# A change to a kernel

A Trainium2 kernel in raw Bass. Each change is traced through the code before it is run; then its result is given, and at the end why.

## The inputs

From the reference program:

~~~python
D_MODEL = 1024
BATCH = 1
SEQ = 512
DEPTH = 1
HEAD_DIM = 64
N_META = 16
BLOCK = 128
NEG_INF = -1e30
SWA_WINDOW = 128
SWA_Q_HEADS = 8
SWA_KV_HEADS = 2
SWA_GROUP = SWA_Q_HEADS // SWA_KV_HEADS
FOX_HEADS = 8
LRU_WIDTH = D_MODEL // 2
LRU_BLOCKS = 8
LRU_BLOCK_DIM = LRU_WIDTH // LRU_BLOCKS
CONV_WIDTH = 4
LRU_C = 8.0
REL_BUCKETS = 32
REL_MAX_DIST = 128
D_FF = ((-(-8 * D_MODEL // 3)) + 255) // 256 * 256
N_BRANCH = 3
SPLIT_SIZES = (
    SWA_Q_HEADS * HEAD_DIM,
    SWA_KV_HEADS * HEAD_DIM,
    SWA_KV_HEADS * HEAD_DIM,
    FOX_HEADS * HEAD_DIM,
    FOX_HEADS * HEAD_DIM,
    FOX_HEADS * HEAD_DIM,
    FOX_HEADS,
    LRU_WIDTH,
    LRU_WIDTH,
    N_BRANCH * D_MODEL,
)
IN_COLS = sum(SPLIT_SIZES)
M_HEADS = 4
M_HEAD_DIM = 128
M_WIDTH = M_HEADS * M_HEAD_DIM
CHUNK = 64
D_HEADS = 4
D_HEAD_DIM = 64
D_V_DIM = 2 * D_HEAD_DIM
D_WIDTH = D_HEADS * D_V_DIM
ROPE_THETA = 500000.0
ROPE_DIM = D_HEAD_DIM // 4
Q_BLOCK = 128
N_GROUPS = 4
TOP_K = 2
EPS = 1e-6
def setup_inputs(seed=0):
    out = dict(first_inputs(seed))
    for name, value in second_inputs(seed + 1).items():
        if name != "x":
            out[name + "_2"] = value
    return out
def setup_inputs(seed=0):
    import zlib
    import numpy as np
    out = dict(_drawn_inputs(seed))
    spreads = {}
    factors = {'norm_mix': 3.549,
     'swa_sinks': 64.0,
     'lru_b_r': 8.0,
     'lru_b_i': 8.0,
     'norm1_w_2': 4.739,
     'b_igate_2': 193.353,
     'conv_b_2': 52.608,
     'mlstm_norm_w_2': 18.208,
     'q_norm_w_2': 7.626,
     'k_norm_w_2': 8.0,
     'lam_q1_2': 50.616,
     'lam_k1_2': 50.544,
     'lam_q2_2': 8.0,
     'lam_k2_2': 6.194,
     'subln_w_2': 16.701,
     'b_rg_2': 20.962,
     'b_re_2': 26.088,
     'norm2_w_2': 4.766}
    for name, (base, spread) in spreads.items():
        noise = np.random.default_rng([zlib.crc32(name.encode()), seed]).standard_normal(out[name].shape)
        drawn = base * np.exp(spread * noise) if base else spread * noise
        out[name] = __import__('jax').numpy.asarray(drawn.astype(out[name].dtype))
    for name, factor in factors.items():
        out[name] = (out[name] * factor).astype(out[name].dtype)
    return out
~~~

## The kernel

This version passes the check below. Parts that the changes do not touch are left out, as marked.

~~~python
from contextlib import ExitStack
import numpy as np
import concourse.bass as bass
from concourse import mybir
F32 = mybir.dt.float32
F32R = mybir.dt.float32r
BF16 = mybir.dt.bfloat16
I32 = mybir.dt.int32
U32 = mybir.dt.uint32
ALU = mybir.AluOpType
ACT = mybir.ActivationFunctionType
AX_X = mybir.AxisListType.X
P = 128
D = 1024
KC = D // P
S = 512
M = 16
T = S + M
NB = S // P
DH = 64
W1 = 512
C1 = W1 // P
# ... lines 23 to 30 left out
NE = 32
NG = 4
EPG = NE // NG
DE = 256
LOST = -1e30
CAP = P // 2
NOV = (2 * S - 1) // (CAP + 1)
BASE = NE // 2 + 1
NPAIR = BASE + NOV - 2
SLOTS = 6
NOBODY = 8191.0
# ... lines 42 to 48 stand in the diff
    CO[_k] = _at
    _at += _w
CTOT = _at
def constants():
# ... lines 53 to 66 left out
    c[:32, CO["onehot"]:CO["onehot"] + SKEW] = (bucket[None] == np.arange(32)[:, None]) & inside
    freq = np.float32(500000.0) ** (-np.arange(0, 16, 2, dtype=np.float32) / np.float32(16))
# ... lines 69 to 75 stand in the diff
ROWS_B = [("b_ada_2", 48), ("norm1_w_2", 8), ("conv_w_2", 32), ("conv_b_2", 8), ("mlstm_norm_w_2", 4),
          ("subln_w_2", 1), ("norm2_w_2", 8), ("c_2", 8), ("q_norm_w_2", 1), ("k_norm_w_2", 1)]
def column_of():
    at, col = 0, {}
    for rows, start in ((ROWS_A, 0), (ROWS_B, P)):
        at = start
# ... lines 82 to 89 left out
    def __call__(self, ins, k=1):
# ... lines 91 to 98 left out
    def slab(name, kind, outs, banks=4):
# ... lines 100 to 171 left out
SLABS, GROUPS, BANK = plan_dense()
SLAB_OF = {s["name"]: s for s in SLABS}
# ... lines 174 to 197 left out
MIX_FLOW = flow_of(("yc", 0), ("gate", 2, 1, 1))
# ... lines 199 to 202 left out
MIX_AT = 8
# ... lines 204 to 247 left out
        before = {}
# ... lines 249 to 252 left out
    for chain, events in CHAINS.items():
# ... lines 254 to 258 left out
CHAINS = dict(
# ... lines 260 to 262 left out
               ("xtm_copied", 8), ("h2t_copied", 4), ("choice_exp", 1), ("g2_even", 1), ("y1_scaled", 4)],
# ... lines 264 to 275 stand in the diff
)
SHARED = shared_events()
def build_program(nc, a, out):
    ctx = ExitStack()
    with ctx:
        sems, shared = {}, dict(SHARED)
        def S_(name):
            name = shared.get(name, (name, 0))[0]
            if name not in sems:
                sems[name] = ctx.enter_context(nc.semaphore(name))
            return sems[name]
        def when(name, value):
            return S_(name), shared.get(name, (name, 0))[1] + value
        base = (nc.sbuf_base + 63) // 64 * 64
        KB = 1024
        def at(name, kb, shape, dt=F32):
            return nc.alloc_sbuf_tensor_at(name, [P] + list(shape), dt, offset=int(base + kb * KB))[:]
# ... lines 293 to 295 left out
        small = at("small", 7.0, [256])
# ... lines 297 to 303 left out
        rb = at("rb", 9.0, [36])
        stat = at("stat", 9.25, [64])
# ... lines 306 to 308 left out
        AH, AL = AHt[:, :, M:], ALt[:, :, M:]
# ... lines 310 to 319 left out
        QO = at("QO", W0, [3, C1, S])
        kf = at("kf", W0 + 24, [C1, T])
        OLs = [at(f"OL{b}", W0 + 8 * b, [C1, S], F32R) for b in range(3)]
# ... lines 323 to 338 left out
        merged = at("merged", Z0 + 26.75, [KC, S])
        OH = at("OH", Z0 + 42.75, [C1, S], F32R)
# ... lines 341 to 383 left out
        AT = at("AT", 20, [2, 2 * P])
# ... lines 385 to 391 stand in the diff
        T0 = 26
        R0 = 99
        lg = at("lg", T0 + 2, [NB, NG + NE])
        em = at("em", T0 + 2.75, [NB, NE])
# ... lines 396 to 407 stand in the diff
        later = at("later", R0 + 10.75, [NE])
        gd = at("gd", R0 + 10.875, [NB, NG])
        ge = at("ge", R0 + 10.9375, [NB, NG])
        gc = at("gc", R0 + 11, [NB, NG])
        gh = at("gh", R0 + 11.0625, [NB, NG])
        eover = at("eover", R0 + 11.125, [NOV + 1], I32)
# ... lines 414 to 421 stand in the diff
        def K(name, w=None):
# ... lines 423 to 428 stand in the diff
            return pcol[:, COL[name] + c:COL[name] + c + n]
        h2_dram = nc.dram_tensor("h2_rows", (S, D), F32, kind="Internal").ap()
# ... lines 431 to 517 left out
        shift1, scale1, gate1, shift2, scale2, gate2 = (mod[:, 8 * i:8 * i + 8] for i in range(6))
# ... lines 519 to 521 left out
        steps = []
# ... lines 523 to 527 left out
        for k, w in enumerate(steps):
            w["done"] = sum(x["last"] for x in steps[:k])
# ... lines 530 to 535 stand in the diff
            if b == 1:
                return (g1a if c % 4 < 2 else g1b)[:, c % 2, :]
            return g2a[:, c, :] if c < 2 else g2b[:, c - 2, :] if c < 6 else g1a[:, c - 6, :]
        def merged2(c):
            return (merged2a if c < 4 else merged2b)[:, c % 4, :]
# ... lines 541 to 605 left out
        choice_gap, choice_exp, weight1, weight2 = (r4[:, n, :] for n in (0, 1, 2, 3))
# ... lines 607 to 610 left out
        def _(sp):
# ... lines 612 to 617 left out
            for s in SLABS:
# ... lines 619 to 639 left out
                if s["name"] == ("wo2", 2):
                    sp.wait_ge(*when("m2_lo", KC))
# ... lines 642 to 644 left out
                if s["name"] == ("qf", 0):
                    sp.wait_ge(*when("skew_written", 16))
                    lines = skew[P - 1:P - 1 + P * (8 * SKEW - 1)].rearrange("(p n) -> p n", p=P)
                    for h in range(8):
# ... lines 649 to 654 stand in the diff
            sp.wait_ge(*when("overflow_ready", 1))
# ... lines 656 to 658 left out
            with sp.If(more_tiles(sp)):
# ... lines 660 to 662 left out
                for n in range(2):
                    sp.wait_ge(*when(f"y_stored{n}", 16 * len(range(n, NPAIR, 2))))
# ... lines 665 to 669 left out
            for t in range(NB):
                sp.wait_ge(*when("out_ready", t + 1))
                sp.dma_start(out[0, P * t:P * t + P, :], xtm[:, t, :]).then_inc(S_("out_stored"), 16)
            sp.wait_ge(*when("out_stored", 16 * NB))
        @block.gpsimd
        def _(pool):
# ... lines 676 to 691 left out
                                    pattern=[[1, P]], channel_multiplier=-1).then_inc(S_("pool_set"), 1)
# ... lines 693 to 707 stand in the diff
                pool.indirect_dma_start(out=Xg[:, t % 2, :], out_offset=None, in_=h2_dram,
                                        in_offset=bass.IndirectOffsetOnAxis(ap=tok[:, 0, t:t + 1], axis=0),
                                        bounds_check=S - 1, oob_is_err=False).then_inc(S_(f"xg_landed{t % 2}"), 16)
            def scatter(t):
                pool.wait_ge(*when("y_even", t + 1))
                pool.wait_ge(*when("y_odd", t + 1))
                pool.indirect_dma_start(out=y_dram, out_offset=bass.IndirectOffsetOnAxis(ap=tok[:, 1, t:t + 1], axis=0),
                                        in_=Yt[:, t % 2, :], in_offset=None,
# ... lines 716 to 724 stand in the diff
# ... lines 725 to 734 left out
        eps = small[:, 255:256]
        @block.scalar
        def _(act):
            chain = Count(S_("act_chain"))
            def link(ins):
                chain(ins)
                act.wait_ge(chain.sem, chain.n)
# ... lines 742 to 790 left out
            nc.scalar.activation(small[:, 36:40], small[:, 32:36], ACT.Exp, scale=-1.0).then_inc(S_("lam_exp"), 1)
            def copy_out(g, dst, src, scale=1.0, func=ACT.Copy):
                nc.scalar.activation(dst, src, func, scale=scale).then_inc(S_(f"bank_free{BANK[g][0]}"), 1)
            def lru_gates(c):
# ... lines 795 to 800 left out
                nc.scalar.activation(la[:, c, :], r, ACT.Exp, scale=ls, bias=ls).then_inc(S_("act_chain"), 1)
                chain.n += 1
                nc.scalar.activation(r, r, ACT.Tanh, scale=ls, bias=ls).then_inc(S_("lru_tanh"), 1)
            def cum_copy(h):
# ... lines 805 to 807 left out
# ... lines 808 to 813 stand in the diff
# ... lines 814 to 823 left out
                if at_ in qk_at and steps[qk_at[at_]]["end"]:
                    for n in (at_, at_ + 1):
# ... lines 826 to 831 left out
                        if parts[n]["kind"] == "swa":
                            h = parts[n]["h"]
                            nc.scalar.activation(stat[:, 24 + n % 4:25 + n % 4], sinkb[:, h:h + 1], ACT.Exp, bias=peak
                                                 ).then_inc(S_("swa_sink"), 1)
# ... lines 836 to 841 stand in the diff
# ... lines 842 to 849 left out
            def root(tag, dst, src):
                act.wait_ge(*when(tag + "_ms", 1))
                nc.scalar.activation(dst, src, ACT.Sqrt).then_inc(S_(tag + "_root"), 1)
            def norm_split(tag, shift):
                o = 52 if tag == "n_one" else 44
                root(tag, stat[:, o:o + 4], stat[:, o - 4:o])
                for n in range(KC):
                    act.wait_ge(*when(tag + "_normed", n + 1))
                    if shift is None:
                        ins = nc.scalar.activation(AH[:, n, :], nout[:, n % 2, :], ACT.Copy)
# ... lines 860 to 877 stand in the diff
# ... lines 878 to 885 left out
            def gates_sums():
                act.wait_ge(*when("if_g", 1))
                link(nc.scalar.activation(ifr[0:4, 4, :], bank(6)[0:4], ACT.Copy))
                nc.scalar.activation(ifr[0:4, 2, :], bank(7)[0:4], ACT.Copy).then_inc(S_("if_g4"), 1)
            def gates_guard():
                act.wait_ge(*when("if_guard", 1))
                link(nc.scalar.activation(ifr[0:4, 6, :], ifr[0:4, 6, :], ACT.Exp))
                act.wait_ge(*when("if_cols", 1))
                nc.scalar.activation(small[:, 80:96], bank(5, 16), ACT.Copy).then_inc(S_("if_ready"), 1)
# ... lines 895 to 939 left out
            def mix2_piece(at_):
# ... lines 941 to 967 left out
                if at_ == DN_SPREAD + 2:
                    done = SLAB_OF[("branch2", 0, 1)]["outs"][-1]
                    split_outputs2(1, qkd[:, 0], [("df_normed", C1), ("dense_ready", GROUPS[done] + 1), ("m2_ol", 1)])
# ... lines 971 to 976 stand in the diff
                    for c in range(C1):
                        act.wait_ge(*when("lru_ratio", c + 1))
                        nc.scalar.activation(xc[:, c, :], xc[:, c, :], ACT.Sqrt).then_inc(S_("lru_sqrt"), 1)
                if name == ("ffg", 0):
                    norm_split("n_ffn", None)
                if name == ("if", 0):
# ... lines 983 to 985 left out
                    act.wait_ge(*when("lam_sums", 2))
# ... lines 987 to 999 stand in the diff
                    if k in ("vf", "vm", "vd", "branch", "branch2", "wo", "wo2", "ffo", "ffu", "qm", "km") or g[0] == "va":
# ... lines 1001 to 1058 left out
            def rows_copy(c):
                act.wait_ge(*when("x_major", c + 1))
                nc.scalar.activation(xtm[:, :, P * c:P * c + P], bank(6 + c % 2).rearrange("p (t n) -> p t n", t=NB), ACT.Copy
                                     ).then_inc(S_("xtm_copied"), 1)
            def end(s):
# ... lines 1064 to 1067 left out
                if k == "ffu":
                    for c in (2 * name[1], 2 * name[1] + 1):
                        freed(act, ("ffu", c))
                        nc.scalar.activation(FH[:, c, :], ftmp[:, c % 2, :], ACT.Copy).then_inc(S_("f_hi"), 1)
                if k in ("wo", "wo2"):
                    tag = "n_ffn" if k == "wo" else "n_two"
                    for c in (2 * name[1], 2 * name[1] + 1):
                        freed(act, (k, c))
                        if k == "wo2" and c >= 4:
# ... lines 1077 to 1084 stand in the diff
                        c = 2 * name[1] + c + (C1 if k == "km" else 0)
# ... lines 1086 to 1091 left out
                if name == ("km", 0):
                    act.wait_ge(*when("angles", 1))
                    nc.scalar.activation(sin, ang[:, 0, :], ACT.Sin).then_inc(S_("sincos"), 1)
                    nc.scalar.activation(cos, ang[:, 1, :], ACT.Sin).then_inc(S_("sincos"), 1)
            for s in W_SLABS:
# ... lines 1097 to 1120 left out
                elif not any(f[0][0]["h"] <= s["h"] <= f[-1][0]["h"] for f in (MIX_FLOW, FLOW2)):
                    begin(s)
# ... lines 1123 to 1135 stand in the diff
            act.wait_ge(*when("group_gap", 1))
# ... lines 1137 to 1139 left out
            act.wait_ge(*when("choice_gap", 1))
            nc.scalar.activation(choice_exp, choice_gap, ACT.Exp).then_inc(S_("choice_exp"), 1)
            act.wait_ge(*when("g2_mm", 1))
            nc.scalar.activation(g2row[:, 0:512], bank(2), ACT.Copy).then_inc(S_("g2_even"), 1)
# ... lines 1144 to 1183 left out
        def _(dve):
            V = nc.vector
            chain = Count(S_("dve_chain"))
            def link(ins):
                chain(ins)
                dve.wait_ge(chain.sem, chain.n)
# ... lines 1190 to 1256 left out
                V.scalar_tensor_tensor(stage[:, h, :], bank(6 + h % 2, SKEW), -1.0, K("dist_mask"), ALU.mult, ALU.add
                                       ).then_inc(S_("stage_ready"), 1)
# ... lines 1259 to 1357 left out
                V.tensor_tensor(ifr[0:4, 6, :], ifr[0:4, 2, :], ifr[0:4, 5, :], ALU.subtract).then_inc(S_("if_guard"), 1)
                V.tensor_scalar(ifr[0:4, 5, :], ifr[0:4, 5, :], -1.0, None, ALU.mult).then_inc(S_("if_negm"), 1)
# ... lines 1360 to 1394 left out
                V.tensor_tensor(qkm[:, 0, h, :], bank(4), d, ALU.mult).then_inc(S_("ml_h"), 1)
# ... lines 1396 to 1411 left out
                V.tensor_tensor(x, x, t, ALU.add).then_inc(S_("qk_roped"), 1)
# ... lines 1413 to 1483 left out
            def angles():
# ... lines 1485 to 1492 left out
                for i, quarter in ((0, 0.0), (1, 0.25)):
# ... lines 1494 to 1508 left out
                    else:
                        ins.then_inc(S_("angles"), 1)
# ... lines 1511 to 1517 stand in the diff
                if weigh and parts[n]["end"]:
# ... lines 1519 to 1531 left out
                if not weigh:
# ... lines 1533 to 1539 left out
                    for m in (n, n + 1):
# ... lines 1541 to 1546 left out
                        V.tensor_tensor_reduce(Sb[:, m % 4, 0:u["L"]], bank(2 + m % 3, u["L"]), u["bias"], 1.0, start, ALU.add, ALU.min,
                                               stat[:, 16 + m % 4:17 + m % 4]).then_inc(S_("mix_scored"), 1)
            def ada_sums(s):
                dve.wait_ge(*when(*landed[s["n"]]))
                i = s["a"]
                if i >= 2:
                    dve.wait_ge(*when("ada_used", i - 1))
# ... lines 1554 to 1561 left out
            def routing_numbers():
                link(V.tensor_scalar(later, K("expert"), -1000.0, None, ALU.add))
                link(V.tensor_tensor_scan(iota, ones, ones, -1.0, ALU.mult, ALU.add))
                link(V.tensor_scalar(thr[:, 0, :], iota[:, 1:8], float(CAP), 0.5, ALU.mult, ALU.add))
# ... lines 1566 to 1578 stand in the diff
                dve.wait_ge(*when("ada_used", 24))
# ... lines 1580 to 1584 left out
                V.tensor_tensor(small[0:DH, 68:70], small[0:DH, 64:68:2], small[0:DH, 65:68:2], ALU.mult).then_inc(S_("lam_prod"), 1)
# ... lines 1586 to 1594 stand in the diff
            def begin(s, split=True):
                name = s["name"]
                k = name[0]
                after = SLABS[s["n"] + 1:s["n"] + 2]
# ... lines 1599 to 1604 stand in the diff
                    norm_apply("n_ffn", hT, col("norm_ffn", 0, 8), True)
                if name == ("ffo", 0):
                    modulation()
                if name == ("if", 0):
# ... lines 1609 to 1611 left out
                    link(V.tensor_tensor(nlam, small[:, 71:72], small[:, 70:71], ALU.subtract))
# ... lines 1613 to 1631 stand in the diff
            def evacuate(s, gs):
                k = s["name"][0]
                for g in gs:
                    if k == "branch":
# ... lines 1636 to 1641 left out
                        if b:
                            freed(dve, g)
                            merged_at(dve, "m1", KC * (b - 1) + c)
                            V.tensor_tensor(merged[:, c, :], merged[:, c, :], tile, ALU.add).then_inc(S_("m1_merged"), 1)
                    elif k == "branch2":
# ... lines 1647 to 1652 left out
                        if b:
                            freed(dve, g)
                            merged_at(dve, "m2", c)
                            V.tensor_tensor(merged2(c), merged2(c), tile, ALU.add).then_inc(S_("m2_merged"), 1)
                    elif k in ("wo", "wo2", "ffo"):
                        src = ready(g)
                        n = g[1]
                        if k == "wo2":
                            ins = V.scalar_tensor_tensor(hT[:, n, :], src, gate1[:, n:n + 1], hT[:, n, :], ALU.mult, ALU.add)
# ... lines 1662 to 1669 stand in the diff
                        gg = ("ffg", c)
# ... lines 1671 to 1696 left out
            def end(s):
# ... lines 1698 to 1730 left out
# ... lines 1731 to 1736 stand in the diff
# ... lines 1737 to 1793 left out
            V.tensor_tensor(gd, gl, gmax.unsqueeze(2).to_broadcast([P, NB, NG]), ALU.subtract).then_inc(S_("group_gap"), 1)
# ... lines 1795 to 1797 left out
            link(V.tensor_scalar(gc, gh, -1.0, -LOST, ALU.add, ALU.mult))
# ... lines 1799 to 1805 stand in the diff
# ... lines 1806 to 1842 left out
            V.tensor_tensor(inrow, iota.unsqueeze(1).to_broadcast([P, 2 * NB, P]), row.unsqueeze(2).to_broadcast([P, 2 * NB, P]),
# ... lines 1844 to 1854 stand in the diff
# ... lines 1855 to 1857 left out
# ... lines 1858 to 1865 stand in the diff
# ... lines 1866 to 1907 left out
        def _(pe):
# ... lines 1909 to 1918 left out
            def pieces(s):
# ... lines 1920 to 1936 left out
                for j, g in enumerate(s["outs"]):
# ... lines 1938 to 1950 left out
                    for c in range(nk):
                        first, last = c == 0, c == nk - 1
# ... lines 1953 to 1998 left out
# ... lines 1999 to 2009 stand in the diff
# ... lines 2010 to 2014 left out
                if c == KC - 1:
                    ins.then_inc(S_("router_mm"), 1)
# ... lines 2017 to 2021 left out
            def ada_columns(i):
# ... lines 2023 to 2025 left out
                ins.then_inc(S_("ada_used"), 1)
            def gates_rows():
# ... lines 2028 to 2031 left out
                MM(bank(7)[0:4], ident[f8, 4:8], ifr[f8, 3, :], start=True, stop=True).then_inc(S_("if_g"), 1)
            def gates_columns():
# ... lines 2034 to 2036 left out
                ins.then_inc(S_("if_cols"), 1)
            def ml_spread(h):
# ... lines 2039 to 2044 stand in the diff
                MM(bank(6), sel, ifr[0:4, 5, :], start=True, stop=True).then_inc(S_("ml_bc"), 1)
            def ml_guard(h):
                pe.wait_ge(*(when("ml_h", h) if h else when("gs_rows", 1)))
# ... lines 2048 to 2086 left out
            def qk_swap(c):
# ... lines 2088 to 2272 left out
            def begin(s):
# ... lines 2274 to 2280 left out
                if name == ("if", 0):
# ... lines 2282 to 2295 left out
                    for j in range(2):
                        MM(bank(6, 1, j), small[0:DH, 68 + j:69 + j].to_broadcast([DH, P]), ones[0:DH, 0:1],
                           start=True, stop=True).then_inc(S_("lam_sums"), 1)
# ... lines 2299 to 2301 left out
            def end(s):
# ... lines 2303 to 2310 left out
                if name == ("km", 0):
                    pe.wait_ge(*when("gain_two", 1))
# ... lines 2313 to 2318 stand in the diff
                if name == ("xc", 0):
# ... lines 2320 to 2338 left out
            for s in SLABS:
# ... lines 2340 to 2352 left out
                elif s["name"] == MIX_FLOW[0][0]["name"]:
                    for at_, (s, nth, done, last) in enumerate(MIX_FLOW):
# ... lines 2355 to 2362 left out
                        next(piece)
# ... lines 2364 to 2370 stand in the diff
                        if nth == 0:
# ... lines 2372 to 2379 left out
                elif not any(f[0][0]["h"] <= s["h"] <= f[-1][0]["h"] for f in FLOWS):
                    begin(s)
# ... lines 2382 to 2389 stand in the diff
                                rows_of(2 * i - 1)
# ... lines 2391 to 2394 left out
            for b in (2, 3):
                pe.wait_ge(*when(f"bank_free{b}", max(BANK[g][1] + 1 for g in GROUPS if BANK[g][0] == b)))
# ... lines 2397 to 2400 left out
            pe.wait_ge(*when("spots_ready", 1))
# ... lines 2402 to 2476 left out
~~~

## The check

Each version is built for the chip and then run in the instruction-level simulator with its race detector on. The run must end, and the outputs must be finite and agree with the reference within bounds. A version can fail by a data race, a semaphore race, a deadlock, NaN or inf, wrong values, a read of memory that it has not written, or a refusal by the build. The simulator fills memory that was never written with NaN and refuses most reads of bytes that still belong to an earlier tile.

## Change 1, to the kernel above

~~~diff
--- before.py
+++ after.py
@@ -42,7 +42,7 @@
 QA, KA, VA, QF, KF, VF, FL, XC, YC, GT = 0, 512, 640, 768, 1280, 1792, 2304, 2312, 2824, 3336
 QM, KM, VM, OM, IF, QD, KD, VD, GM, GD = 0, 512, 1024, 1536, 2048, 2056, 2568, 3080, 3592, 4616
 CW = dict(ident=P, halves=P, rope_swap=P, dist_mask=SKEW, inv_freq=1, onehot=SKEW, strict=P, expert=NE,
-          token=NB)
+          ids=4 * NB)
 CO = {}
 _at = 0
 for _k, _w in CW.items():
@@ -69,7 +69,8 @@
     c[:, CO["inv_freq"]] = np.where(r % DH < 16, freq[r % 8], 0.0)
     c[:, CO["strict"]:CO["strict"] + P] = r[:, None] < r[None, :]
     c[:, CO["expert"]:CO["expert"] + NE] = np.arange(NE)
-    c[:, CO["token"]:CO["token"] + NB] = np.arange(NB) * P + r[:, None]
+    ids = np.arange(2)[:, None, None] + 2 * (np.arange(NB)[None, :, None] * P + r[None, None, :]) + 1
+    c[:, CO["ids"]:CO["ids"] + 4 * NB] = np.stack([ids // 32, ids % 32], axis=2).reshape(4 * NB, P).T
     return c
 ROWS_A = [("norm_mix", 8), ("conv_w", 16), ("conv_b", 4), ("lru_b_r", 4), ("lru_b_i", 4), ("lru_lambda", 4),
           ("norm_ffn", 8), ("norm_final", 8)]
@@ -264,12 +265,12 @@
     dve_steps=[("xs_ready", 5), ("cols", 1), ("ul_ready", 8), ("um_ready", 1), ("uml_ready", 1),
                ("lam_abs", 1), ("lru_cols", 1), ("cols_b", 1), ("stage_ready", 8), ("conv_ready", 4), ("cum_ready", 2), ("lru_psum_read", 4), ("lru_scanned", 4), ("lru_done", 4),
                ("ada_summed", 24), ("mod_ready", 1), ("lam_prod", 2), ("h_final", 8), ("if_cum", 1),
-               ("if_guard", 1), ("if_negm", 1), ("angles", 1), ("ml_h", 4), ("ml_gated", 4), ("qk_roped", 8), ("df_normed", 4),
-               ("router_scaled", 1), ("group_gap", 1), ("choice_gap", 1), ("choices", 1), ("spots_ready", 1),
+               ("if_guard", 1), ("if_negm", 1), ("angles", 1), ("router_scaled", 1), ("ml_h", 4), ("ml_gated", 4), ("qk_roped", 8), ("df_normed", 4),
+               ("group_gap", 1), ("choice_gap", 1), ("choices", 1), ("spots_ready", 1),
                ("overflow_ready", 1), ("tokens_ready", 1), ("choice_weights", 1), ("g2_odd", 1), ("out_ready", 4)],
     pe_steps=[("col_mm", 1), ("us_ready", 8), ("um_mm", 1), ("col_b_mm", 1), ("dist_mm", 8),
               ("lru_mm", 4), ("cum_rows", 8), ("ada_used", 24),
-              ("ffo_used", 10), ("lam_sums", 2), ("if_g", 1), ("if_cols", 1), ("qk_swap", 8), ("router_mm", 1),
+              ("ffo_used", 10), ("lam_sums", 2), ("if_g", 1), ("if_cols", 1), ("qk_swap", 8),
               ("x_major", 8), ("g2_mm", 1), ("spots_used", 1)],
     sp_moves=[("skew_written", 16), ("sbias_landed", 128), ("out_stored", 64)],
     pool_moves=[("bd_landed", 64), ("pos_landed", 16), ("gs_written", 32), ("gs_landed", 32)],
@@ -385,7 +386,7 @@
         g2row = at("g2row", 22, [D])
         Xg = at("Xg", 26, [2, D])
         xtm = at("xtm", 111.8125, [NB, D])
-        h2t = at("h2t", 127.8125, [2, D])
+        h2t = [at(f"h2t{t}", kb, [D]) for t, kb in enumerate((127.8125, 131.8125, 10, 14))]
         Yt = at("Yt", 127.8125, [2, D])
         iota = at("iota", 110.8125, [P])
         yg = at("yg", 159.8125, [NB, 2 * D])
@@ -396,12 +397,12 @@
         cnd = at("cnd", T0 + 3.25, [NB, NE])
         ohs = at("ohs", T0 + 3.75, [2, NB, NE])
         both = at("both", T0 + 4.75, [NB, NE])
-        inrow = at("inrow", T0, [2 * NB, P])
-        inpair = at("inpair", T0 + 4, [2 * NB, 2, NPAIR])
+        inrow = at("inrow", T0, [2 * NB, P], BF16)
+        inpair = at("inpair", T0 + 4, [2 * NB, 2, NPAIR], BF16)
+        here = at("here", T0 + 5, [2 * NB, NPAIR])
         prod = at("prod", T0 + 6, [2, NB, NE])
         steps7 = at("steps7", T0 + 7, [NE, 7])
         ovm = at("ovm", T0 + 6, [NOV, NE])
-        wr = at("wr", R0 + 8, [KC, NG + NE])
         eN = at("eN", R0 + 9.25, [4, NE])
         r4 = at("r4", R0 + 9.75, [32, NB])
         r8 = at("r8", R0 + 10.25, [16, 2, NB])
@@ -414,8 +415,8 @@
         tok = at("tok", R0 + 11.25, [2, NPAIR], U32)
         thr = at("thr", R0 + 11.5, [2, 7])
         places = at("places", R0 + 11.5625, [2, NE])
-        ids = at("ids", 111.3125, [2 * NB, 2])
-        gaps = at("gaps", 111.375, [2, NPAIR])
+        gaps = at("gaps", 111.375, [NPAIR])
+        spot = at("spot", 111.5, [NPAIR])
         psum = ctx.enter_context(nc.psum_tensor("psum", [P, 8 * 512], F32))[:]
         def bank(b, n=512, at_=0):
             return psum[:, 512 * b + at_:512 * b + at_ + n]
@@ -423,6 +424,8 @@
             return cst[:, CO[name]:CO[name] + (w or CW[name])]
         ident = K("ident")
         wsq = small[:, 208:224].rearrange("p (n j) -> p n j", j=2)
+        ids = K("ids").rearrange("p (n j) -> p n j", j=2)
+        wr = K("dist_mask", KC * (NG + NE)).rearrange("p (k n) -> p k n", k=KC)
         ada_acc = [K("dist_mask", 256), K("onehot", 256)]
         vfm = [K("dist_mask", 256), K("onehot", 256)]
         def col(name, c=0, n=1):
@@ -530,6 +533,8 @@
         MIX_PIECES = steps[-1]["pv"] + 1
         assert len(MIX_FLOW) >= MIX_AT + MIX_PIECES and len(DIST_FLOW) >= 4
         FOX_OUT = steps[N_FOX // 2 - 1]["pv"] + 2
+        SWA_OUT = [w["pv"] for w in steps if w["last"]][-2] + 2
+        assert MIX_AT + SWA_OUT > max(n for n, f in enumerate(MIX_FLOW) if f[0]["name"] == ("branch", 1, 1)) + 1
         def gate_tile(b, c):
             if b == 0:
                 return merged[:, c, :]
@@ -649,6 +654,7 @@
                         sp.dma_start(sbias[:, h, :], lines[:, SKEW * h:SKEW * h + BAND]).then_inc(S_("sbias_landed"), 16)
             sp.wait_ge(*when("dense_ready", len(GROUPS)))
             load_expert(sp, 1, 1, NE // 2 + 1)
+            sp.wait_ge(*when("h2_stored", 16 * NB))
             load_expert(sp, 2, 0, 2)
             sp.wait_ge(*when("n_two_summed", KC))
             load_expert(sp, 2, 1, NE // 2 + 2)
@@ -693,15 +699,15 @@
             for n in range(KC):
                 freed(pool, ("ffo", n))
             pool.dma_start(posi, a["positions_2"][0].partition_broadcast(P)).then_inc(S_("pos_landed"), 16)
+            pool.wait_ge(*when("ada_used", 24))
+            for w, c0, n in ((a["w_rg_2"], 0, NG), (a["w_re_2"], NG, NE)):
+                pool.dma_start(wr[:, :, c0:c0 + n], w[0].rearrange("(k p) n -> p k n", p=P)).then_inc(S_("router_landed"), 16)
             pool.wait_ge(*when("gs_rows", 1))
             for n in range(2):
                 pool.dma_start(gs_dram[n].rearrange("(c p) -> c p", p=P), gsT[0:KC, P * n:P * n + P]).then_inc(S_("gs_written"), 16)
             pool.wait_ge(*when("gs_written", 32))
             for n, x in enumerate((gain8, shift8)):
                 pool.dma_start(x, gs_dram[n].rearrange("(p k) -> p k", p=P)).then_inc(S_("gs_landed"), 16)
-            pool.wait_ge(*when("m2_lo", KC))
-            for w, c0, n in ((a["w_rg_2"], 0, NG), (a["w_re_2"], NG, NE)):
-                pool.dma_start(wr[:, :, c0:c0 + n], w[0].rearrange("(k p) n -> p k n", p=P)).then_inc(S_("router_landed"), 16)
             def gather(t):
                 if t >= 2:
                     pool.wait_ge(*when("tx_done", t - 1))
@@ -716,9 +722,8 @@
                                         bounds_check=2 * S - 1, oob_is_err=False).then_inc(S_(f"y_stored{t % 2}"), 16)
             for t in range(NB):
                 pool.wait_ge(*when("h2t_copied", t + 1))
-                pool.dma_start(h2_dram[P * t:P * t + P, :], h2t[:, t % 2, :]).then_inc(S_(f"h2_stored{t % 2}"), 16)
-            for n in range(2):
-                pool.wait_ge(*when(f"h2_stored{n}", 16 * len(range(n, NB, 2))))
+                pool.dma_start(h2_dram[P * t:P * t + P, :], h2t[t]).then_inc(S_("h2_stored"), 16)
+            pool.wait_ge(*when("h2_stored", 16 * NB))
             pool.wait_ge(*when("tokens_ready", 1))
             gather(0)
             gather(1)
@@ -808,6 +813,9 @@
                 nc.scalar.activation(cbias[:, h, :], psum[:, 2048 + 1024 * (h % 2):2048 + 1024 * (h % 2) + T], ACT.Copy
                                      ).then_inc(S_("cum_copied"), 1)
             def mix_piece(at_):
+                if at_ == SWA_OUT:
+                    done = SLAB_OF[("branch", 1, 1)]["outs"][-1]
+                    split_outputs(2, QO[:, 0], [("mix_out", 7), ("dense_ready", GROUPS[done] + 1), ("m1_ol", 2 * C1)], C1 - 1)
                 if at_ == FOX_OUT:
                     split_outputs(1, QO[:, 1], [("mix_out", 4), ("dense_ready", GROUPS[SLAB_OF[("branch", 0, 1)]["outs"][-1]] + 1),
                                                 ("m1_ol", C1)])
@@ -836,6 +844,9 @@
                 if at_ in pv_at and steps[pv_at[at_]]["last"]:
                     w = steps[pv_at[at_]]
                     act.wait_ge(*when("mix_pv", pv_at[at_] + 1))
+                    if w is steps[-1]:
+                        nc.scalar.activation(OH[:, C1 - 1, :], bank(7), ACT.Copy).then_inc(S_("m1_oh"), 1)
+                        return
                     nc.scalar.activation(QO[:, 1 if w["kind"] == "fox" else 0, w["pair"], :], bank(7), ACT.Copy
                                          ).then_inc(S_("mix_out"), 1)
             def norm_squares(tag, src, stored):
@@ -860,18 +871,18 @@
                     else:
                         ins = nc.scalar.activation(AH[:, n, :], nout[:, n % 2, :], ACT.Identity, bias=shift[:, n:n + 1])
                     ins.then_inc(S_(tag + "_hi"), 1)
-            def split_outputs(b, src, needs):
+            def split_outputs(b, src, needs, chunks=C1):
                 for sem_name, value in needs:
                     act.wait_ge(*when(sem_name, value))
-                for c in range(C1):
+                for c in range(chunks):
                     nc.scalar.activation(OH[:, c, :], src[:, c, :], ACT.Copy).then_inc(S_("m1_oh"), 1)
             def split_outputs2(b, src, needs):
                 for sem_name, value in needs:
                     act.wait_ge(*when(sem_name, value))
                 nc.scalar.activation(OH2, src, ACT.Copy).then_inc(S_("m2_oh"), 1)
-            def split_merged(tag, src, last_gate):
+            def split_merged(tag, src, last_gate, n0):
                 act.wait_ge(*when("dense_ready", GROUPS[SLAB_OF[last_gate]["outs"][-1]] + 1))
-                for n in range(KC):
+                for n in range(n0, n0 + 4):
                     merged_at(act, tag, (2 if tag == "m1" else 1) * KC + n)
                     nc.scalar.activation(AH[:, n, :], src(n), ACT.Copy, scale=0.5).then_inc(S_(tag + "_hi"), 1)
             def gates_rows():
@@ -971,6 +982,13 @@
             def begin(s, split=True):
                 name = s["name"]
                 k = name[0]
+                if name in (("branch", 2, 1), ("wo", 0)):
+                    split_merged("m1", lambda n: merged[:, n, :], ("gate", 2, 1, 1), 4 if k == "wo" else 0)
+                if name in (("branch2", 1, 1), ("wo2", 0)):
+                    split_merged("m2", merged2, ("gate2", 1, 1, 1), 4 if k == "wo2" else 0)
+                if name == ("wo2", 0):
+                    nc.scalar.activation(small[:, 244:245], eps, ACT.Sqrt).then_inc(S_("act_chain"), 1)
+                    chain.n += 1
                 if split:
                     feed(s["h"] + 1)
                 if name == ("qf", 1):
@@ -987,13 +1005,6 @@
                     nc.scalar.activation(small[:, 70:72], bank(6, 2), ACT.Exp).then_inc(S_("lam_exps"), 1)
                 if name == ("gate", 0, 0, 0):
                     split_outputs(0, QO[:, 2], [("lru_done", C1)])
-                if name == ("branch", 2, 0):
-                    done = SLAB_OF[("branch", 1, 1)]["outs"][-1]
-                    split_outputs(2, QO[:, 0], [("mix_out", 8), ("dense_ready", GROUPS[done] + 1), ("m1_ol", 2 * C1)])
-                if k == "wo" and name[1] == 0:
-                    split_merged("m1", lambda n: merged[:, n, :], ("gate", 2, 1, 1))
-                if k == "wo2" and name[1] == 0:
-                    split_merged("m2", merged2, ("gate2", 1, 1, 1))
             def evacuate(s, gs):
                 k = s["name"][0]
                 for g in gs:
@@ -1077,8 +1088,8 @@
                             act.wait_ge(*when("n_two_summed", c - 3))
                         sq = merged[:, c, :] if k == "wo" else sq2[:, c % 4, :]
                         nc.scalar.activation(sq, hT[:, c, :], ACT.Square).then_inc(S_(tag + "_squared"), 1)
-                        if k == "wo2" and c:
-                            rows_copy(c - 1)
+                        if k == "wo2" and c >= 2:
+                            rows_copy(c - 2)
                 if k in ("qm", "km"):
                     for c in range(2):
                         freed(act, (k, 2 * name[1] + c))
@@ -1123,13 +1134,12 @@
                     evacuate(s, s["outs"])
                     end(s)
             root("n_two", stat[:, 44:48], stat[:, 40:44])
+            rows_copy(KC - 2)
             rows_copy(KC - 1)
             act.wait_ge(*when("xtm_copied", KC))
             act.wait_ge(*when("n_two_rms", 1))
             def h2_copy(t):
-                if t >= 2:
-                    act.wait_ge(*when(f"h2_stored{t % 2}", 16 * (t // 2)))
-                nc.scalar.activation(h2t[:, t % 2, :], xtm[:, t, :], ACT.Copy, scale=stat[:, 48 + t:49 + t]
+                nc.scalar.activation(h2t[t], xtm[:, t, :], ACT.Copy, scale=stat[:, 48 + t:49 + t]
                                      ).then_inc(S_("h2t_copied"), 1)
             h2_copy(0)
             h2_copy(1)
@@ -1511,7 +1521,13 @@
             def mix_piece(at_):
                 if at_ == FOX_OUT:
                     split_outputs(1)
+                if at_ == SWA_OUT:
+                    split_outputs(2, C1 - 1)
                 k, weigh = at_ // 2, at_ % 2
+                if at_ == steps[-1]["pv"]:
+                    dve.wait_ge(*when("m1_oh", 3 * C1))
+                    V.tensor_tensor(OLs[0][:, C1 - 1, :], bank(7), OH[:, C1 - 1, :].bitcast(F32), ALU.subtract
+                                    ).then_inc(S_("m1_ol"), 1)
                 if k >= len(steps):
                     return
                 n = 2 * k
@@ -1566,13 +1582,9 @@
                 link(V.tensor_scalar(thr[:, 1, :], thr[:, 0, :], -1.0, None, ALU.add))
                 link(V.tensor_scalar(places[:, 0, :], K("expert"), NE // 2 - 0.5, float(CAP), ALU.is_ge, ALU.mult))
                 link(V.scalar_tensor_tensor(places[:, 1, :], places[:, 0, :], -0.5 * NE / CAP, K("expert"), ALU.mult, ALU.add))
-                for c in range(2):
-                    V.tensor_scalar(ids[:, NB * c:NB * c + NB, 0], K("token"), 1.0, None, ALU.add).then_inc(S_("dve_chain"), 1)
-                    V.tensor_scalar(ids[:, NB * c:NB * c + NB, 1], K("token"), 2.0, c + 1.0, ALU.mult, ALU.add).then_inc(S_("dve_chain"), 1)
-                    chain.n += 2
             def router_scale():
                 dve.wait_ge(*when("router_shift", 1))
-                link(V.tensor_tensor(rb, bank(7, NG + NE), rb, ALU.add))
+                link(V.tensor_tensor(rb, bank(6, NG + NE), rb, ALU.add))
                 dve.wait_ge(*when("router_landed", 32))
                 V.tensor_tensor(wr, wr, gain.unsqueeze(2).to_broadcast([P, KC, NG + NE]), ALU.mult).then_inc(S_("router_scaled"), 1)
             def modulation():
@@ -1586,9 +1598,9 @@
                 V.tensor_scalar(small[:, 112:116], col("subln_w_2").to_broadcast([P, 4]), 0.8, None, ALU.mult
                                 ).then_inc(S_("lam_prod"), 1)
             nlam = small[:, 97:98]
-            def split_outputs(b):
+            def split_outputs(b, chunks=C1):
                 m = MIXERS[b]
-                for c in range(C1):
+                for c in range(chunks):
                     dve.wait_ge(*when("m1_oh", C1 * b + c + 1))
                     V.tensor_tensor(OLs[m][:, c, :], QO[:, m, c, :], OH[:, c, :].bitcast(F32), ALU.subtract
                                     ).then_inc(S_("m1_ol"), 1)
@@ -1599,6 +1611,18 @@
                 if after and after[0]["kind"] == "A":
                     summed.append(after[0]["a"])
                     ada_sums(after[0])
+                if name in (("branch", 2, 1), ("wo", 0)):
+                    for n in range(4 if k == "wo" else 0, KC if k == "wo" else 4):
+                        dve.wait_ge(*when("m1_hi", n + 1))
+                        V.scalar_tensor_tensor(AL[:, n, :], merged[:, n, :], 0.5, AH[:, n, :].bitcast(F32), ALU.mult, ALU.subtract
+                                               ).then_inc(S_("m1_lo"), 1)
+                if name in (("branch2", 1, 1), ("wo2", 0)):
+                    for n in range(4 if k == "wo2" else 0, KC if k == "wo2" else 4):
+                        dve.wait_ge(*when("m2_hi", n + 1))
+                        V.scalar_tensor_tensor(AL[:, n, :], merged2(n), 0.5, AH[:, n, :].bitcast(F32), ALU.mult, ALU.subtract
+                                               ).then_inc(S_("m2_lo"), 1)
+                if name == ("wo2", 0):
+                    routing_numbers()
                 if split:
                     feed(s["h"] + 1)
                 if name == ("ffg", 0):
@@ -1613,19 +1637,6 @@
                     link(V.tensor_scalar(nlam, nlam, -0.2, None, ALU.add))
                 if name == ("gate", 0, 0, 0):
                     split_outputs(0)
-                if name == ("branch", 2, 0):
-                    split_outputs(2)
-                if name == ("wo", 0):
-                    for n in range(KC):
-                        dve.wait_ge(*when("m1_hi", n + 1))
-                        V.scalar_tensor_tensor(AL[:, n, :], merged[:, n, :], 0.5, AH[:, n, :].bitcast(F32), ALU.mult, ALU.subtract
-                                               ).then_inc(S_("m1_lo"), 1)
-                if name == ("wo2", 0):
-                    for n in range(KC):
-                        dve.wait_ge(*when("m2_hi", n + 1))
-                        V.scalar_tensor_tensor(AL[:, n, :], merged2(n), 0.5, AH[:, n, :].bitcast(F32), ALU.mult, ALU.subtract
-                                               ).then_inc(S_("m2_lo"), 1)
-                    routing_numbers()
                 if name == ("qf", 1):
                     for c in range(C1):
                         lru_scan(c)
@@ -1662,8 +1673,6 @@
                         else:
                             ins = V.tensor_tensor(hT[:, n, :], src, hT[:, n, :], ALU.add)
                         ins.then_inc(S_(f"bank_free{BANK[g][0]}"), 1)
-                        if g == ("wo2", 0):
-                            router_scale()
                     elif k == "ffu":
                         c = g[1]
                         src = ready(g)
@@ -1731,6 +1740,7 @@
                 if name == ("km", 0):
                     dve.wait_ge(*when("gs_turned", 1))
                     V.tensor_copy(gsT[0:KC, :], bank(7, 2 * P)[0:KC]).then_inc(S_("gs_rows"), 1)
+                    router_scale()
                 if name == ("qm", 1):
                     angles()
             for s in SLABS:
@@ -1799,7 +1809,7 @@
             link(V.tensor_tensor(e4, lg[:, :, NG:].rearrange("p t (g j) -> p t g j", g=NG), gh4, ALU.mult))
             link(V.tensor_tensor(e4, e4, gc.unsqueeze(3).to_broadcast(shape4), ALU.add))
             best(em, later, m1_, ohs[:, 0], cnd)
-            link(V.scalar_tensor_tensor(em, ohs[:, 0], -3e38, em, ALU.mult, ALU.add))
+            link(V.scalar_tensor_tensor(em, ohs[:, 0], 4 * LOST, em, ALU.mult, ALU.add))
             best(em, later, m2_, ohs[:, 1], cnd)
             V.tensor_tensor(choice_gap, m2_, m1_, ALU.subtract).then_inc(S_("choice_gap"), 1)
             V.tensor_tensor(both, ohs[:, 0], ohs[:, 1], ALU.add).then_inc(S_("choices"), 1)
@@ -1844,11 +1854,10 @@
                             ALU.is_equal).then_inc(S_("dve_chain"), 1)
             chain.n += 1
             at_pair = [P, 2 * NB, NPAIR]
-            link(V.tensor_tensor(inpair[:, :, 0, :], iota[:, 0:NPAIR].unsqueeze(1).to_broadcast(at_pair),
+            link(V.tensor_tensor(here, iota[:, 0:NPAIR].unsqueeze(1).to_broadcast(at_pair),
                                  pair.unsqueeze(2).to_broadcast(at_pair), ALU.is_equal))
-            link(V.tensor_tensor(inpair[:, :, 1, :], inpair[:, :, 0, :], ids[:, :, 1:2].to_broadcast(at_pair), ALU.mult))
-            V.tensor_tensor(inpair[:, :, 0, :], inpair[:, :, 0, :], ids[:, :, 0:1].to_broadcast(at_pair), ALU.mult
-                            ).then_inc(S_("spots_ready"), 1)
+            V.tensor_tensor(inpair, here.unsqueeze(2).to_broadcast([P, 2 * NB, 2, NPAIR]),
+                            ids.unsqueeze(3).to_broadcast([P, 2 * NB, 2, NPAIR]), ALU.mult).then_inc(S_("spots_ready"), 1)
             link(V.tensor_tensor(ovm, K("expert", NOV).unsqueeze(2).to_broadcast([P, NOV, NE]),
                                  incl.unsqueeze(1).to_broadcast([P, NOV, NE]), ALU.is_ge))
             ends = r8[:, 9:11].rearrange("p c n t -> p (c n t)")[:, 0:NOV]
@@ -1858,8 +1867,11 @@
             V.tensor_copy(eover[:, 0:NOV], ends).then_inc(S_("overflow_ready"), 1)
             found = bank(6, 2 * NPAIR).rearrange("p (c n) -> p c n", c=2)
             dve.wait_ge(*when("spots_used", 1))
-            link(V.tensor_scalar(gaps, found, 0.5, NOBODY, ALU.is_lt, ALU.mult))
-            V.scalar_tensor_tensor(tok, found, -1.0, gaps, ALU.add, ALU.add).then_inc(S_("tokens_ready"), 1)
+            link(V.tensor_scalar(spot, found[:, 0, :], 32.0, None, ALU.mult))
+            link(V.tensor_tensor(spot, spot, found[:, 1, :], ALU.add))
+            link(V.tensor_scalar(gaps, spot, 0.5, NOBODY, ALU.is_lt, ALU.mult))
+            link(V.scalar_tensor_tensor(tok[:, 1, :], spot, -1.0, gaps, ALU.add, ALU.add))
+            V.tensor_scalar(tok[:, 0, :], tok[:, 1, :], 1, None, ALU.logical_shift_right).then_inc(S_("tokens_ready"), 1)
             dve.wait_ge(*when("group_exp", 1))
             dve.wait_ge(*when("choice_exp", 1))
             link(V.tensor_reduce(pg, ge, AX_X, ALU.add))
@@ -1999,11 +2011,9 @@
             def router_shift():
                 pe.wait_ge(*when("router_landed", 32))
                 for c in range(KC):
-                    ins = MM(bank(7, NG + NE), shift2[:, c:c + 1].to_broadcast([P, P]), wr[:, c, :], start=c == 0, stop=c == KC - 1)
+                    ins = MM(bank(6, NG + NE), shift2[:, c:c + 1].to_broadcast([P, P]), wr[:, c, :], start=c == 0, stop=c == KC - 1)
                 ins.then_inc(S_("router_shift"), 1)
             def rows_of(c):
-                if c == 0:
-                    pe.wait_ge(*when("router_scaled", 1))
                 pe.wait_ge(*when("n_two_squared", c + 1))
                 for t in range(NB):
                     ins = MM(bank(4, 1, t), sq2[:, c % 4, P * t:P * t + P], ones[:, 0:1], start=c == t == 0, stop=c == KC - 1,
@@ -2039,6 +2049,7 @@
                 if h == 0:
                     pe.wait_ge(*when("if_ready", 1))
                     pe.wait_ge(*when("if_negm", 1))
+                    pe.wait_ge(*when("router_scaled", 1))
                 else:
                     pe.wait_ge(*when("ml_m", h))
                 sel = ident[0:4, h:h + 1].to_broadcast([4, P])
@@ -2313,6 +2324,7 @@
                     for n, x in enumerate((gain, shift2)):
                         ins = nc.tensor.transpose(bank(7, P, P * n)[0:KC], x, ident)
                     ins.then_inc(S_("gs_turned"), 1)
+                    router_shift()
                 if name == ("qm", 1):
                     pe.wait_ge(*when("h_final", KC))
                     gates_columns()
@@ -2364,7 +2376,7 @@
                         if last:
                             end(s)
                     pe.wait_ge(*when("mix_scored", N_PARTS))
-                    pe.wait_ge(*when("mix_out", 8))
+                    pe.wait_ge(*when("mix_out", 7))
                 elif s["name"] == FLOW2[0][0]["name"]:
                     for at_, (s, nth, done, last) in enumerate(FLOW2):
                         mix2_piece(at_)
@@ -2382,8 +2394,6 @@
                     for j, _ in enumerate(pieces(s)):
                         if s["name"][0] == "wo2":
                             i = s["name"][1]
-                            if (i, j) == (0, 1):
-                                router_shift()
                             if (i, j) == (1, 0):
                                 rows_of(0)
                             if i and j == 1:
~~~

### Trace

1. Hunks in order.
- Constants: `token` (NB columns) becomes `ids` (4*NB); `cst` grows 12 floats.
- Chains: `router_scaled` moves to after `angles`; `router_mm` leaves `pe_steps`.
- Buffers: `h2t` becomes four [D] tiles at 127.8125, 131.8125, 10 and 14. `inrow` and `inpair` become BF16. `here` and `spot` are new, `gaps` shrinks, `wr` moves into `dist_mask`.
- `SWA_OUT` with an assert. SP waits `h2_stored` before `load_expert(sp, 2, 0, 2)`. Pool loads `wr` after `ada_used` 24 and uses one `h2_stored` semaphore.
- ACT and DVE: `split_outputs(2)` moves into the mix with 3 chunks; the last chunk comes straight from bank 7. `split_merged` runs in two halves. A Sqrt into `small[:, 244:245]` is added. `rows_copy` lags by two.
- Router shift and scale move to `("km", 0)`, in bank 6.
- Token numbers are built from two digits and a shift. PE waits `mix_out` 7.

2. Digits. `ids` = c + 2*token + 1, shape (2, 4, 128). The stack on axis 2 gives (2, 4, 2, 128), and the reshape to 16 rows transposed gives [128, 16], n = c*NB + t, j = digit. The maximum is 1 + 2*511 + 1 = 1024, so high is at most 32 and low at most 31, both exact in bf16. `spot` = 32*high + low, `tok[:, 1]` = spot - 1 = c + 2*token, and one shift right gives token. Empty place: spot 0, gap 8191, `tok[:, 1]` = 8190, `tok[:, 0]` = 4095, both above their bounds of 1023 and 511. Values hold.

3. Is the shift legal? `tok` is U32 on both sides with an integer immediate. The Trainium skill on DVE operands says logical shifts work on raw bits, exact on the 32-bit lane. The producer is wrapped in `link`, so the read is ordered.

4. Space under T0. NOV = 1023//65 = 15, NPAIR = 30. `inrow` takes 8*128*2 = 2048 B, `inpair` 8*2*30*2 = 960 B from T0+4, `here` 960 B from T0+5, ending before `prod` at T0+6. `here` touches the tail of `both` (T0+4.75 to 5.25), but the old `inpair` ran 1920 B from T0+4 and covered those bytes at the same point. `gaps` ends at 111.492, `spot` starts at 111.5 and ends below `xtm` at 111.8125. `iota` ends at 111.3125. No new overlap here. The four-dimensional product has the form of the existing `e4` operations.

5. The constant 4*LOST = -4e30 lies below -1e30, the mask of excluded groups, so the second `best` still avoids the first choice.

6. `h2t[2]` and `h2t[3]` occupy 10 to 18. Does an expert load land there early? `sp.wait_ge(*when("h2_stored", 16 * NB))` precedes `load_expert(sp, 2, 0, 2)`; the `load_expert(sp, 1, 1, NE // 2 + 1)` before it has hidden addresses. The four stores share one semaphore, but every wait is for the full 64, so partial counts from several DMAs mislead nobody. SP's wait depends on Pool, ACT, DVE and PE, none of which needs the `load_expert(sp, 2, 0, 2)` load in printed lines. `h2_copy` follows `xtm_copied` 8 and `n_two_rms`.

7. `wr`: 8*36 = 288 floats in `dist_mask`. `ada_acc[0]` lies there; Pool waits `ada_used` 24 first, the last PE read. `vfm` names the same bytes; its uses are in omitted lines, so nothing printed shows a later write. Router products read `wr` after PE passed `router_scaled` in `ml_spread(0)`, which replaces the removed wait in `rows_of`.

8. Bank 6 at km. PE transposes into 7, then `router_shift` writes 6 after `router_landed` 32. DVE copies 7, then waits `router_shift` and reads 6. PE's next printed writer of bank 6 is `ml_spread(0)`, which waits `router_scaled`. Can the early loads deadlock? Pool needs freed ffo groups and `ada_used` 24, both before km. The `gs_rows` wait comes after the router DMAs, so no circle forms. In the DVE chain, `angles` comes at the end of qm 1 and `router_scaled` at the end of km 0; the table's order fits qm before km, with the gate events earlier.

9. Mix end. m1_oh counts: 4 for LRU, 8 after fox, 11 at `SWA_OUT`, 12 from the direct copy. At `SWA_OUT`, ACT waits `mix_out` 7, branch(1,1)'s `dense_ready` and `m1_ol` 8, so OH chunk 3 is free too. DVE waits 12, then subtracts bank 7 into `OLs[0]` chunk 3, which aliases the q slot of the last pair; `mix_pv` came first, so those scores are over. ACT and DVE read bank 7 one after the other, thanks to that wait.

10. Does PE waiting `mix_out` 7 let bank 7 be overwritten? Branch 2 needs `m1_oh` and `m1_ol` up to 12, and `m1_ol` 12 follows both reads. The printed later users of bank 7 come after branch 2. Another question is whether `mix_out` sits in a hidden chain with count 8, where seven increments would shift later events. That entry is omitted and cannot be settled. `m1_oh` increments fall between its increments, and a chain needs unmixed blocks, so at most one of them could be in such a chain.

11. Merged halves. At begin of branch(2,1), chunks 0 to 3 are final after branch(2,0), and ACT waits gate(2,1,1)'s `dense_ready` before overwriting AH. DVE writes AL after `m1_hi` 1 to 4. At wo 0, chunks 4 to 7 follow, with `m1_hi` 5 to 8. The weights of branch(2,1) were fed a slab earlier, so no wait is circular. The m2 pair has the same shape.

12. rows_copy. End of wo2 1: squares 2 and 3, rows_copy 0 and 1; `rows_of(1)` was issued in slab 1, piece 1, with `n_two_squared` 2 from end of slab 0. Slab 2 `rows_of(3)` needs copies of earlier chunks, done at end of slab 1. Square 6 needs `n_two_summed` 3, from `rows_of(2)`. The tail copies 6 and 7, giving 8 in all.

13. The Sqrt into `small[:, 244:245]` adds one to `act_chain` and one to `chain.n`, so counts agree. `router_mm` on its own semaphore cannot be confused with x_major.

14. No printed line shows a fault. The riskiest new access is the late read of bank 7 and write of `OLs[0]` chunk 3, closed by `dve.wait_ge(*when("m1_oh", 3 * C1))` and PE's need of `m1_ol`. What remains uncertain is the hidden use of `vfm` and the hidden chain entries. The forecast is a pass.

Verdict before the run: it passes the check (chance of passing: 69 in 100).

### Result

The version produced NaN or inf.

~~~text
NonfiniteError: psum has 7448 nonfinite elements, 22.7294921875%
~~~

## Trying a fix

The message's 7448 elements at 22.7294921875% make 32768, or 128 by 256, the size of one half of `AT`. `Xg` slot 0 occupies 26 to 30, the bytes from T0. Rows whose `tok` exceeds `bounds_check` are not gathered and keep stale bytes. Float `inrow` used to cover T0 to T0+4; in BF16 it ends at T0+2, so `em` at T0+2.75 survives with values near -1e30 and -4e30. Projected, these stay finite; likely the expert's gate times its up half, near 1e60, overflows to infinity, about half of the elements in about half of the rows. The repair must leave harmless finite data in T0+2 to T0+4 before `tokens_ready`. Directly after `inrow` those bytes are already dead, as the old `inrow` write shows, and BF16 stays.

~~~diff
--- before.py
+++ after.py
@@ -399,4 +399,5 @@
         both = at("both", T0 + 4.75, [NB, NE])
         inrow = at("inrow", T0, [2 * NB, P], BF16)
+        swept = at("swept", T0 + 2, [NB, P])
         inpair = at("inpair", T0 + 4, [2 * NB, 2, NPAIR], BF16)
         here = at("here", T0 + 5, [2 * NB, NPAIR])
@@ -1854,4 +1855,5 @@
                             ALU.is_equal).then_inc(S_("dve_chain"), 1)
             chain.n += 1
+            link(V.tensor_scalar(swept, iota.unsqueeze(1).to_broadcast([P, NB, P]), 0.0, None, ALU.mult))
             at_pair = [P, 2 * NB, NPAIR]
             link(V.tensor_tensor(here, iota[:, 0:NPAIR].unsqueeze(1).to_broadcast(at_pair),
~~~

`swept` is 4 by 128 floats, 2048 bytes, exactly T0+2 to T0+4. The finite `iota` times zero clears `em`, and `link` completes the write before `tokens_ready` releases the gather. `inpair` starts at T0+4 and `inrow` ends at T0+2, so neither is touched, and the chain count rises with its increment. The old `inrow` wrote these bytes at this point, so no new race is expected. Left-out uses of `vfm` or a later wrong value could still fail. Chance of passing: 83 in 100.

The patched version passed the check.

The pass bears out that stale bytes in T0+2 to T0+4 brought the non-finite values; it does not single out `em`, nor show that the expert product overflowed, which was a guess at left-out lines. The patched version was not run on a chip. The patch cures the fault and keeps BF16, at the price of one more linked DVE operation. Placing `em` outside `Xg` might also mend it.

## Why change 1 failed

The rule that decides the case is read from the code's `bounds_check=S - 1, oob_is_err=False`: a bounds-checked gather leaves skipped rows unwritten. Before the change, the float32 `inrow` protected slot 0 only as a side effect, because it wrote 0 or 1 over the scores.

The stale bytes would be on a chip too. Empty rows scatter to 8190, out of bounds, so their results are dropped. Whether inf reaches a real row depends on expert lines not printed: unclear, not run.

The trace in hindsight. Step 4 fell short. Its sizes are right, but it computed `inrow` as 2048 B and stopped at "No new overlap here". It looked only for bytes newly covered, never for bytes the shrinkage uncovered. The 4096 B `inrow` had been cleaning `lg`, `em`, `cnd` and part of `ohs`.

Step 2 had the other half: 4095 is "above their bounds". It ended at "Values hold" without asking what a skipped row of `Xg` contains. Step 5 checked 4*LOST only for ordering against -1e30, not for where those values lie afterwards.

`Xg = at("Xg", 26, [2, D])`, `T0 = 26`, `em` at `T0 + 2.75` and the new dtype of `inrow` would have shown that the scores stay in slot 0; what the experts make of them is in left-out lines. Step 14's "No printed line shows a fault" was therefore false, and it named the wrong riskiest access. The late bank 7 split it feared stands unchanged in the patched version, which passes.

To carry over. When a scratch tile shrinks, list the bytes it no longer overwrites and find who reads them next. A gather that skips out-of-bounds rows reads nothing into them, so the old contents of its buffer become data.
